# A change to a kernel

A Trainium2 kernel in raw Bass. Each change is traced through the code before it is run; then its result is given, and at the end why.

## The inputs

From the reference program:

~~~python
D_MODEL = 1024
BATCH = 1
SEQ = 1024
DEPTH = 2
N_META = 16
HEAD_DIM = 128
HA = 4
HB = 4
DA = HA * HEAD_DIM
DB = HB * HEAD_DIM
CONV_WIDTH = 4
CHUNK = 64
Q_BLOCK = 128
W_IN_COLS = 4 * DA + 2 * HA + 3 * DB
SSM_WIDTH = D_MODEL
GROUP = 16
N_GROUPS = SSM_WIDTH // GROUP
STATE = 64
D_FF = int(math.ceil(8 * D_MODEL / 3 / 256)) * 256
N_EVEN = (DEPTH + 1) // 2
N_ODD = DEPTH // 2
EPS = 1e-6
kernel_name = "hybrid_deltanet_stickbreak_s5_trunk"
~~~

The reference program's inputs, by name, type and shape:

~~~text
x: float32 [1, 1024, 1024]
meta_tokens: float32 [16, 1024]
norm_mix_pre: float32 [2, 1024]
norm_mix_post: float32 [2, 1024]
norm_ffn_pre: float32 [2, 1024]
norm_ffn_post: float32 [2, 1024]
ffn_w_gate: float32 [2, 1024, 2816]
ffn_w_up: float32 [2, 1024, 2816]
ffn_w_down: float32 [2, 2816, 1024]
hyb_w_in: float32 [1, 1024, 3592]
hyb_conv_w: float32 [1, 4, 1536]
dn_a_log: float32 [1, 4]
dn_dt_bias: float32 [1, 4]
dn_out_norm: float32 [1, 128]
hyb_w_out: float32 [1, 1024, 1024]
ssm_w_in: float32 [1, 1024, 1024]
ssm_lambda_re: float32 [1, 64, 64]
ssm_lambda_im: float32 [1, 64, 64]
ssm_log_step: float32 [1, 64]
ssm_b_re: float32 [1, 64, 64, 16]
ssm_b_im: float32 [1, 64, 64, 16]
ssm_c_re: float32 [1, 64, 16, 64]
ssm_c_im: float32 [1, 64, 16, 64]
ssm_d: float32 [1, 1024]
ssm_w_glu: float32 [1, 1024, 2048]
~~~

## The kernel

This version passes the check below. Parts that the changes do not touch are left out, as marked.

~~~python
from contextlib import ExitStack
import numpy as np
import concourse.bass as bass
from concourse import mybir
F32 = mybir.dt.float32
F32R = mybir.dt.float32r
I32 = mybir.dt.int32
ALU = mybir.AluOpType
ACT = mybir.ActivationFunctionType
P = 128
N_META, SEQ, D = 16, 1024, 1024
T = N_META + SEQ
KT = D // P
HEADS = 4
HD = 128
# ... lines 16 to 25 left out
DQ, DK, DV, DZ, SQ, SK, SV = 0, 4, 8, 12, 16, 20, 24
N_PROJ = 28
FIRST_FILLED = 20
# ... lines 29 to 32 left out
G_CH, STATE, CH = 16, 64, 8
N_GROUPS = D // G_CH
# ... lines 35 to 39 left out
GPT = 8
# ... lines 41 to 60 left out
HB = P // 2
S_LRE, S_LIM, S_LOG, S_BRE, S_BIM, S_CRE, S_CIM, S_D = 0, 32, 64, 96, 608, 1120, 1632, 2144
# ... lines 63 to 65 left out
B_BC, B_PHB, B_PHA, B_PR, B_MAG8, B_D = 0, 256, 384, 456, 528, 532
# ... lines 67 to 76 left out
GROUPS_BEFORE = {"gates": 0, "in_proj": 3, "w_out_a": 87, "w_out_b": 93, "ssm_in": 111, "glu_a": 135, "glu_b": 147}
# ... lines 78 to 87 left out
GATE_DVE = 3
# ... lines 89 to 253 left out
def trunk(nc, xT, wstream, small_in, const_in, s5_in, outT):
    with ExitStack() as ctx:
# ... lines 256 to 266 left out
        x_hi = sb("x_hi", [P, KT, T], F32R)
# ... lines 268 to 295 left out
        bank = [psum[:, i, :] for i in range(8)]
# ... lines 297 to 309 left out
        up_bank, fill_bank = bank[1], bank[2]
# ... lines 311 to 314 left out
        zeros_written = sem("zeros_written")
        x_ready = sem("x_ready")
        group_done = sem("group_done")
        group_free = sem("group_free")
# ... lines 319 to 328 left out
        gate_dve = sem("gate_dve")
# ... lines 330 to 334 left out
        proj_stored = [sem(f"proj_stored{i}") for i in range(2)]
# ... lines 336 to 353 left out
        s5 = {k: sem("s5_" + k) for k in (
            "params", "act", "angles", "tables", "tab_stored", "t_stored",
            "tab_loaded", "mag8_loaded", "m8", "m", "win_t", "win", "k", "k_sb", "k_stored", "set_stored",
            "win_loaded0", "win_loaded1", "win_loaded2", "win_loaded3", "a_loaded0", "a_loaded1", "b_loaded0", "b_loaded1",
            "u_loaded0", "u_loaded1", "u_loaded2", "u_loaded3",
            "v", "v_read", "x", "y", "y_sb", "y_stored", "y_loaded", "gelu", "hi", "lo")}
# ... lines 360 to 408 left out
        def _(sp):
# ... lines 410 to 418 left out
            def load_u(m):
                if m >= U_BUFS:
                    sp.wait_ge(s5["y"], m - U_BUFS + 1)
                if m < 4:
                    sp.wait_ge(u_stored[m], 16 * 2)
                else:
                    sp.wait_ge(u_moved[m % 2], 16 * (m // 2 - 1))
                sp.dma_start(s5_u_in[m % U_BUFS].rearrange("p g j -> p (g j)"),
                             s5_u[m].rearrange("t (c g) j -> (t c) (g j)", g=GPT)).then_inc(s5[f"u_loaded{m % U_BUFS}"], 16)
            def load_y(m):
                sp.wait_ge(s5["y_stored"], 16 * (m + 2))
                sp.wait_ge(s5["gelu"], m + 1)
                sp.dma_start(z["yh"].rearrange("p (r j) -> p r j", r=CH),
                             s5_y[m].rearrange("(r c) (g j) -> (c g) r j", r=CH, g=GPT)
                             ).then_inc(s5["y_loaded"], 16)
            def copy_toeplitz(m):
                sp.wait_ge(s5["k_stored"], (m + 2) * (16 * CH))
                for t in range(CH):
                    sp.dma_start(s5_set[m][t * G_CH:t * G_CH + G_CH, A_TOEPLITZ:N_SET_ALL].rearrange("c (g w) -> c g w", g=GPT),
                                 s5_k[:, m, :, t * G_CH:t * G_CH + P]).then_inc(s5["t_stored"], 16)
            def s5_first_loads(m):
                load_phases(m)
                load_out_weights(m, m)
                load_u(m)
            def s5_tile(m):
                s = m % 2
                if m + 4 < KT:
                    sp.wait_ge(s5["v"], m + 1)
                    load_win(m + 4)
                if m + 2 < KT:
                    sp.wait_ge(s5["x"], m + 1)
                    load_phases(m + 2)
                if m:
                    load_y(m - 1)
                if m and m + 3 < KT:
                    load_u(m + 3)
                if m + 2 < KT:
                    sp.wait_ge(s5["y"], m + 1)
                    load_out_weights(m + 2, s)
            sp.dma_start(const[:, 0:2 * P], const_in[:, 0:2 * P]).then_inc(params_loaded, 16)
            sp.dma_start(small[:], small_in).then_inc(params_loaded, 16)
# ... lines 460 to 462 left out
            for at, end in ((C_INCL, C_LEVEL), (C_SEL, N_CONST_USED)):
                sp.dma_start(const[:, at:end], const_in[:, at:end]).then_inc(zeros_written, 16)
            masks = lambda x: x.rearrange("p (l c) -> p l c", c=P)
            for half, r in enumerate(half_rows):
                cols = slice(HB * half, HB * half + HB)
                at, end = C_LEVEL, C_LEVEL + P * (LEVELS - 1)
                sp.dma_start(masks(const[r, at:end])[:, :, 0:HB], masks(const_in[r, at:end])[:, :, cols]
                             ).then_inc(zeros_written, 16)
                sp.dma_start(const[r, end:end + HB], const_in[r, C_ID:C_ID + P][:, cols]).then_inc(zeros_written, 16)
            def by_channel(name, slab):
                return slab.rearrange("(g c) w -> c g w", g=GPT) if name[0:3] == "glu" else slab
            for name, count, slots in STREAM:
# ... lines 475 to 510 left out
                elif name == "ffn0":
                    with sp.Fori(0, TOEPLITZ_LAG) as i:
                        load(i)
                    sp.wait_ge(zeros_written, 16 * 11)
# ... lines 515 to 574 left out
        def _(pe):
# ... lines 576 to 582 left out
            def tile_groups(name, i, group0, js=None):
                _, slots = slots_of(name)
                for j, slot in list(enumerate(slots))[js or slice(None)]:
                    pe.wait_ge(split_done, split_value(name, i, j))
                    for c, cut in enumerate(CUTS):
                        g = group0 + (i * len(slots) + j) * len(CUTS) + c
                        pe.wait_ge(group_free, g + 1)
# ... lines 590 to 609 left out
            def cut_groups(name, i, group0, c, js):
                _, slots = slots_of(name)
                for j in js:
                    pe.wait_ge(split_done, split_value(name, i, j))
                    pe.wait_ge(group_free, group0 + len(slots) * c + j + 1)
# ... lines 615 to 766 left out
            b_p, b_up, b_t, b_s0, b_s1, b_x, b_y, b_z = (
# ... lines 768 to 867 left out
            def dn_vn(n):
# ... lines 869 to 871 left out
                heads(lambda h, hs: mm(b_s1[:, hs], w["u"][:, hs], w["vt"][:, hs], start=True, stop=True)).then_inc(dn["vn"], 1)
# ... lines 873 to 889 left out
            def dn_o_turn(n):
                pe.wait_ge(dn["o_norm"], n + 1)
                heads(lambda h, hs: pe.transpose(b_s0[:, hs], v[n % 2]["vt"][:, hs], ident)).then_inc(dn["o_t"], 1)
# ... lines 893 to 989 left out
            pe.wait_ge(group_free, 6 + GATE_GROUPS + len(CUTS) * N_PROJ)
# ... lines 991 to 1001 left out
            pe.wait_ge(sk["o_lo"], HEADS * BLOCKS)
# ... lines 1003 to 1012 left out
            def ssm_piece(i, c, tiles=range(4)):
                for j in tiles:
                    pe.wait_ge(split_done, split_value("ssm_in", i, j))
                    g = GROUPS_BEFORE["ssm_in"] + 12 * i + 4 * c + j
                    pe.wait_ge(group_free, g + 1)
                    if (i, j) == (0, 0):
                        halved_gemm(bank[4 * c % 6], 0, CUTS[c], 6 + c).then_inc(group_done, 1)
                        continue
                    for k in range(KT):
                        last = gemm(bank[(4 * c + j) % 6], j, k, k, CUTS[c], k == 0, k == KT - 1)
                    last.then_inc(group_done, 1)
            def ssm_late(hs):
                for h in hs:
                    j, c = divmod(h, 3)
                    if c == 0:
                        pe.wait_ge(split_done, split_value("ssm_in", 1, j))
                    if h > 1:
                        pe.wait_ge(group_free, 6 + GROUPS_BEFORE["ssm_in"] + 12 + h - 1)
                    for k in range(KT):
                        last = gemm(bank[6 + h % 2], j, k, k, CUTS[c], k == 0, k == KT - 1)
                    last.then_inc(group_done, 1)
            ssm_piece(0, 0, (0, 1))
            norm_sum(2, 1, 1)
# ... lines 1036 to 1044 stand in the diff
                win = z["win"][m % 4]
                pe.wait_ge(s5[f"win_loaded{m % 4}"], 16 * (m // 4 + 1))
                pe.wait_ge(s5[f"u_loaded{m % U_BUFS}"], (m // U_BUFS + 1) * 16)
                pe.wait_ge(s5["v_read"], m + 1)
                for part in range(2):
                    for q in range(QP):
                        for b in range(2):
                            r = slice(STATE * b, STATE * b + STATE)
                            o = bank[q][r, part * NJ:part * NJ + NJ]
                            last = mm(o, win[part][:, q, r], s5_u_in[m % U_BUFS][:, 2 * q + b, :], start=True, stop=True)
                last.then_inc(s5["v"], 1)
            def s5_outputs(m):
                s, turn = m % 2, m // 2
                w = z["sets"][s]
                half = [slice(STATE * b, STATE * b + STATE) for b in range(2)]
                pe.wait_ge(s5[f"b_loaded{s}"], (turn + 1) * 16)
                pe.wait_ge(s5["y_sb"], m + 1)
                js = slice(FIRST_Y, NJ)
                for q in range(QP):
                    o = [bank[4 + b][:, q * NY:q * NY + NY] for b in range(2)]
                    for b in range(2):
                        mm(o[b], w["t"][:, 2 * q + b, :], s5_u_in[m % U_BUFS][:, 2 * q + b, js], start=True, stop=False)
                    if q == 0:
                        pe.wait_ge(s5["x"], m + 1)
                    for b in range(2):
                        mm(o[b], w["wout"][0][half[b], q, :], z["x"][0][half[b], q, js], start=False, stop=False)
                    for b in range(2):
                        last = mm(o[b], w["wout"][1][half[b], q, :], z["x"][1][half[b], q, js], start=False, stop=True)
                last.then_inc(s5["y"], 1)
            def glu_steps(items, ks):
                for t in items:
                    for v in range(2):
                        j = 2 * (t // 3) + v
                        if ks.start == 0:
                            pe.wait_ge(split_done, split_value("glu_a", 0, j))
                        for k in ks:
                            pe.wait_ge(s5["lo"], k + 1)
                            last = gemm(glu_bank(t, v), slots_of("glu_a")[1][j], k, k, LATE_CUTS[t % 3], k == 0, k == KT - 1)
                        if ks.stop == KT:
                            last.then_inc(group_done, 1)
            ssm_late((0,))
            pe.wait_ge(group_free, 6 + GROUPS_BEFORE["ssm_in"] + 12)
            s5_states(0)
            ssm_late((1, 2))
            s5_states(1)
            ssm_late((3, 4))
            s5_outputs(0)
            s5_states(2)
            ssm_late((5, 6))
            s5_outputs(1)
            s5_states(3)
# ... lines 1096 to 1112 stand in the diff
            glu_steps((0, 1, 2), range(7, 8))
            for t in range(3, 5):
                glu_groups("glu_a", 0, t, t // 3, t % 3)
            glu_steps((5,), range(7, 8))
# ... lines 1117 to 1131 left out
        def _(act):
# ... lines 1133 to 1137 left out
            def norm_load(r, c):
                a, n = cuts_of(r)[c]
                if r == 4 and c == 2:
                    act.wait_ge(nm_stored[0], 16 * 7)
                elif r == 0:
                    pass
                elif c == 2:
                    act.wait_ge(x_ready, 2 * (3 * r + 1))
                elif r > 0:
                    act.wait_ge(x_ready, 2 * (3 * (r - 1) + (3 if c == 0 else 2)))
                act.dma_start(nv["h"][c % 2][:, :, 0:n], stream_in[r][:, :, a:a + n]).then_inc(nm_loaded[c % 2], 16)
            def norm_square(r, c, m):
# ... lines 1150 to 1159 left out
                for half in range(2):
                    ks = slice(4 * half, 4 * half + 4)
                    if r and not m:
                        act.wait_ge(*acc_complete(r, c, half))
                    elif r:
                        act.wait_ge(nm_resid, 2 * (3 * (r - 1) + c) + half + 1)
                    A(sq[half][:, :, 0:n], x[:, ks], ACT.Square).then_inc(nm_square, 1)
            def norm_root(r, c, m):
# ... lines 1168 to 1174 left out
                A(rs, rs, ACT.Exp, scale=-0.5).then_inc(nm_root, 1)
# ... lines 1176 to 1183 left out
            def norm_high(r, c):
                a, n = cuts_of(r)[c]
                h = first_h[c] if r == 0 else nv["h"][c % 2]
                for half in range(2):
                    ks = slice(4 * half, 4 * half + 4)
                    act.wait_ge(nm_normed, 2 * (3 * r + c) + half + 1)
                    A(x_hi[:, ks, a:a + n], h[:, ks, 0:n], ACT.Copy).then_inc(nm_high, 1)
            norm_load(0, 0)
            act.wait_ge(eps_ready, 3)
            for _i in range(6):
                act.sem_inc(group_free, 1)
            for i in range(2):
                act.sem_inc(proj_stored[i], 16)
# ... lines 1197 to 1207 left out
            early = s5_tables(carve, S5_EARLY_AT)
            act.wait_ge(x_ready, 6)
            act.dma_start(early["par"], s5_in).then_inc(s5["params"], 16)
# ... lines 1211 to 1215 left out
            act.wait_ge(gate_dve, 1)
            for c, (a, n) in enumerate(CUTS):
# ... lines 1218 to 1220 left out
                A(ga[0:4, at:at + n], bank[3 + c][0:4, 0:n], ACT.Identity, bias=small[0:4, DT_BIAS:DT_BIAS + 1]
                  ).then_inc(group_free, 1)
            cb, ct, po = conv_views(carve)
            def proj_store(u, s):
                act.dma_start(proj[u][:, FRONT:T_ROWS], po[s % 2]).then_inc(proj_stored[s % 2], 16)
            def conv_tiles(i):
                for s in range(4):
                    u = 4 * i + s
                    par = s % 2
                    act.wait_ge(conv_done, u + 1)
                    for c, (a, n) in enumerate(CUTS):
                        act.wait_ge(group_done, GATE_GROUPS + 3 * u + c + 1)
                        A(cb[par][:, 3 + a:3 + a + n], bank[(3 * s + c) % 6][:, 0:n], ACT.Copy).then_inc(group_free, 1)
                    act.wait_ge(conv_done, u + 3)
                    act.wait_ge(proj_stored[par], (2 * i + s // 2 + 1) * 16)
                    A(po[par], ct[par], ACT.Silu).then_inc(proj_out, 1)
                    act.wait_ge(proj_out, u + 3)
                    proj_store(u, s)
            def plain_tiles(tiles, func, scale=1.0):
                for u in tiles:
                    i, s = divmod(u, 4)
                    par = s % 2
                    act.wait_ge(proj_stored[par], (2 * i + s // 2 + 1) * 16)
                    for c, (a, n) in enumerate(CUTS):
                        act.wait_ge(group_done, GATE_GROUPS + 3 * u + c + 1)
                        last = A(po[par][:, a:a + n], bank[(3 * s + c) % 6][:, 0:n], func, scale=scale)
                        last.then_inc(group_free, 1)
                    act.wait_ge(group_free, 6 + GATE_GROUPS + 3 * u + 3)
# ... lines 1249 to 1254 stand in the diff
            ch(A(gb[0:4, tokens], ga[0:4, tokens], ACT.Abs))
            ch.sync()
# ... lines 1257 to 1262 stand in the diff
                              zeros.rearrange("p (a t) -> p a t", a=1).to_broadcast([P, 4, FRONT])
                              ).then_inc(zeros_written, 16)
            no_lag = (LAGS - CH) * G_CH
# ... lines 1266 to 1310 stand in the diff
                    act.wait_ge(dn["qk_raw"], n - 1)
                    act.wait_ge(dn["qd"], n - 1)
                for m, x in ((DK, "k"), (DQ, "q"), (DV, "v")):
                    act.dma_start(h4(w[x]), proj[m:m + 4, :, n * P:n * P + P].rearrange("m p t -> p m t")
                                  ).then_inc(dn[f"qkv_loaded{n % 2}"], 16)
            def dn_load_z(n):
                if n > 1:
# ... lines 1318 to 1323 stand in the diff
                u = FIRST_FILLED + tile
                g = GATE_GROUPS + 3 * u + c
                if c == 0 and tile > 1:
                    act.wait_ge(proj_stored[u % 2], 16 * (1 + u // 2))
                act.wait_ge(group_done, g + 1)
                A(filled_out[u % 2][:, a:a + n], (bank[c] if tile == 0 else fill_bank)[:, 0:n], ACT.Copy
                  ).then_inc(group_free, 1)
                if c == len(CUTS) - 1:
                    act.wait_ge(group_free, 6 + g + 1)
                    act.dma_start(proj[u][:, FRONT:T_ROWS], filled_out[u % 2]).then_inc(proj_stored[u % 2], 16)
# ... lines 1334 to 1347 stand in the diff
                A(v[r], v[n % 2][x], ACT.Square).then_inc(dn["squares"], 1)
            def dn_square_k(n):
# ... lines 1350 to 1352 left out
            def dn_ln_k(n):
                act.wait_ge(dn["sums"], 2 * n + 1)
                ch(A(v["rk"], b_x, ACT.Ln, bias=eps_col))
            def dn_exp_k(n):
                ch.sync()
                A(v["rk"], v["rk"], ACT.Exp, scale=-0.5).then_inc(dn["rk"], 1)
            def dn_ln_q(n):
                act.wait_ge(dn["sums"], 2 * n + 2)
                ch(A(v["rq"], b_x, ACT.Ln, scale=float(HD), bias=sb_eps[:, 1:2]))
            def dn_exp_q(n):
                ch.sync()
                A(v["rq"], v["rq"], ACT.Exp, scale=-0.5).then_inc(dn["rq"], 1)
            def dn_decay(n):
                w = v[n % 2]
                act.wait_ge(dn["expo"], n + 1)
                A(w["lt"], w["lt"], ACT.Exp).then_inc(dn["decay"], 1)
                A(w["ecol"], w["ecol"], ACT.Exp).then_inc(dn["ecol"], 1)
            def dn_eg(n):
                act.wait_ge(dn["expo"], n + 1)
                A(v[n % 2]["eg"], b_y, ACT.Exp).then_inc(dn["eg"], 1)
            def dn_vt(n):
# ... lines 1374 to 1376 left out
                A(v[n % 2]["vt"], b_z, ACT.Copy).then_inc(dn["vt"], 1)
            def dn_p_sb(n, lev):
                act.wait_ge(dn["p"], level_event(n, lev) + 1)
                r = half_rows[1] if lev == LEVELS - 1 else slice(0, P)
                A(v[n % 2]["p"][r], blocks2(b_p)[r], ACT.Copy).then_inc(dn["p_sb"], 1)
                filled_evac_at(n, lev)
            def dn_vn_sb(n):
                act.wait_ge(dn["vn"], n + 1)
                A(v[n % 2]["t2"], b_s1, ACT.Copy).then_inc(dn["vn_sb"], 1)
            def dn_o_scale(n):
                w = v[n % 2]
                act.wait_ge(dn["o"], n + 1)
                for h in range(HEADS):
                    hs = slice(h * P, h * P + P)
                    last = A(w["vt"][:, hs], b_s0[:, hs], ACT.Square, accum_out=w["ss"][:, h:h + 1])
                ch(last)
                ch.sync()
                ch(A(w["ss"], w["ss"], ACT.Ln, scale=1.0 / HD, bias=eps_col))
                ch.sync()
                A(w["ss"], w["ss"], ACT.Exp, scale=-0.5).then_inc(dn["o_scale"], 1)
            def dn_high(half):
# ... lines 1398 to 1403 stand in the diff
            dn_exp_k(0)
            dn_eg(0)
# ... lines 1406 to 1463 left out
            act.wait_ge(proj_stored[0], 16 * (1 + N_PROJ // 2))
            act.wait_ge(proj_stored[1], 16 * (N_PROJ // 2))
# ... lines 1466 to 1504 left out
            def sb_high(g):
                q0, nq, _ = query_block(g % BLOCKS)
                act.wait_ge(sk["o"], g + 1)
                A(x_hi[:, HEADS + g // BLOCKS, q0:q0 + nq], bank[6 + g % 2][:, 0:nq], ACT.Copy).then_inc(sk["o_hi"], 1)
# ... lines 1509 to 1511 left out
            for g in range(HEADS * BLOCKS):
                sb_evac(g)
                if g + 2 < HEADS * BLOCKS:
                    sb_gates(g + 2)
                    if (g + 2) % BLOCKS == BLOCKS - 1 and g // BLOCKS < HEADS - 2:
                        act.wait_ge(proj_stored[1], 16 * (1 + N_PROJ // 2))
# ... lines 1518 to 1523 left out
            act.wait_ge(sk["o_lo"], HEADS * BLOCKS)
            norm_load(1, 0)
            norm_load(1, 1)
            def w_out_a():
                for s in range(2):
                    for c, (a, n) in enumerate(CUTS):
                        act.wait_ge(group_done, GROUPS_BEFORE["w_out_a"] + 3 * s + c + 1)
                        A(acc[:, s, a:a + n], bank[3 * s + c][:, 0:n], ACT.Copy).then_inc(group_free, 1)
            def w_out_b(c, js):
                a, n = CUTS[c]
                for j in js:
                    act.wait_ge(group_done, GROUPS_BEFORE["w_out_b"] + 6 * c + j + 1)
                    A(acc[:, 2 + j, a:a + n], bank[j][:, 0:n], ACT.Copy).then_inc(group_free, 1)
# ... lines 1537 to 1561 left out
            def ffn(layer, r):
                base = layer * PAIRS
                gate, f = ffn_views(carve)
                def step(i, st, first=False):
# ... lines 1566 to 1569 left out
                    A(gate[st % 2][:, 0:n], bank[2 * (st % 2)][:, 0:n], ACT.Silu).then_inc(silu_done, 1)
# ... lines 1571 to 1573 left out
                    A(act_hi[:, st % 2, a:a + n], f[st % 2][:, 0:n], ACT.Copy).then_inc(act_high, 1)
# ... lines 1575 to 1578 left out
                def build_win(m, part):
# ... lines 1580 to 1582 left out
                    A(zb["win"][part].rearrange("p q s -> p (q s)"), bank[7], ACT.Copy).then_inc(s5["win"], 1)
# ... lines 1584 to 1637 left out
                if r + 1 == 4:
                    norm_store(4, 0)
                    norm_square(4, 1, 0)
                    norm_load(4, 2)
# ... lines 1642 to 1650 left out
                norm_root(r + 1, 0, 1)
                norm_square(r + 1, 1, 0)
# ... lines 1653 to 1659 stand in the diff
            ffn(0, 1)
            z = s5_views(carve)
            def ssm_evac(i, c, js):
                a, n = CUTS[c]
                for j in js:
                    g = GROUPS_BEFORE["ssm_in"] + 4 * c + j
                    act.wait_ge(group_done, g + 1)
                    A(u_third(j, c), bank[(4 * c + j) % 6][:, 0:n].rearrange("p (j s) -> p j s", s=CH),
                      ACT.Copy).then_inc(group_free, 1)
                    if c == 2:
                        act.wait_ge(group_free, 6 + g + 1)
                        act.dma_start(s5_u[j].rearrange("s c j -> c s j"), u_steps(j)).then_inc(u_stored[j], 16)
            def ssm_late_evac(hs):
                for h in hs:
                    j, c = divmod(h, 3)
                    a, n = CUTS[c]
                    g = GROUPS_BEFORE["ssm_in"] + 12 + h
                    if c == 0 and j > 1:
                        act.wait_ge(u_moved[j % 2], 16)
                    act.wait_ge(group_done, g + 1)
                    A(u_third(4 + j, c), bank[6 + h % 2][:, 0:n].rearrange("p (j s) -> p j s", s=CH),
                      ACT.Copy).then_inc(group_free, 1)
                    if c == 2:
# ... lines 1683 to 1701 stand in the diff
                A(z["m8"][m % 2][:, :, 1:NJ], z["mag8"][:, m].rearrange("p (q o) -> p q o", o=1)
                  .to_broadcast([P, QP, NJ - 1]), ACT.Copy).then_inc(s5["m8"], 1)
            ssm_evac(0, 2, range(4))
# ... lines 1705 to 1710 left out
            def s5_out(m):
                if m + 2 < KT:
                    s5_decays(m + 2)
                act.wait_ge(s5["y"], m + 1)
                act.wait_ge(s5["y_stored"], m * 16 + 16)
                A(z["y"].rearrange("p (q b) j -> p b q j", b=2), psum[:, 4:6, :].rearrange("p b (q j) -> p b q j", q=QP),
                  ACT.Copy).then_inc(s5["y_sb"], 1)
                act.wait_ge(s5["y_sb"], m + 2)
                act.dma_start(s5_y[m], z["y"].rearrange("p g j -> p (g j)")).then_inc(s5["y_stored"], 16)
            def s5_gelu(m):
                act.wait_ge(s5["y_loaded"], (m + 1) * 16)
                if m > 1:
                    act.wait_ge(s5["lo"], m - 1)
                A(gelu_out[m % 2].rearrange("p (j s) -> p s j", s=CH),
                  z["yh"].rearrange("p (r j) -> p r j", r=CH)[:, ::-1, :], ACT.Gelu_apprx_tanh).then_inc(s5["gelu"], 1)
            def s5_high(m):
                act.wait_ge(s5["gelu"], m + 2)
                A(x_hi[:, m, N_META:T], gelu_out[m % 2], ACT.Copy).then_inc(s5["hi"], 1)
            ssm_late_evac(range(0, 5))
            for i in range(4):
                act.wait_ge(u_stored[i], 16 * 2)
# ... lines 1732 to 1747 stand in the diff
                s5_high(m - 1)
            s5_gelu(KT - 1)
            s5_high(KT - 1)
            gate, _f = ffn_views(carve)
            act.wait_ge(s5["lo"], KT)
            norm_load(3, 0)
            norm_load(3, 1)
            def glu_sigmoid(items):
                for t in items:
                    n = LATE_CUTS[t % 3 if t < 15 else (t - 15) // 3][1]
                    act.wait_ge(group_done, GROUPS_BEFORE["glu_a"] + 2 * t + 2)
# ... lines 1759 to 1785 left out
        def _(dve):
# ... lines 1787 to 1806 left out
            def norm_pre(r, c):
# ... lines 1808 to 1811 left out
                for k in range(KT):
                    at = pre_w[r] + k
                    last = V.scalar_tensor_tensor(out=h[:, k, 0:n], in0=h[:, k, 0:n], scalar=small[:, at:at + 1],
# ... lines 1815 to 1824 stand in the diff
                                    ).then_inc(x_ready, 1)
            V.memset(sb_eps[:, 0:1], EPS).then_inc(eps_ready, 1)
            V.memset(sb_eps[:, 1:2], EPS * HD).then_inc(eps_ready, 1)
# ... lines 1828 to 1836 left out
            V.memset(gb, 0.0).then_inc(gate_dve, 1)
# ... lines 1838 to 1840 left out
            norm_low(0, 0)
            norm_low(0, 1)
# ... lines 1843 to 1852 left out
            with dve.Fori(0, 3) as i:
                ch.enter(i, 0, 12)
                for s in range(4):
                    u, par = 4 * i + s, s % 2
                    dve.wait_ge(group_free, 6 + GATE_GROUPS + 3 * u + 3)
# ... lines 1858 to 1872 left out
            V.reciprocal(rows[32:36, tokens], rows[32:36, tokens]).then_inc(gate_dve, 1)
# ... lines 1874 to 1878 left out
            V.tensor_tensor_scan(rows[0:4, :], keep[0:4, :], ga[0:4, :], 0.0, mul, add).then_inc(gate_dve, 1)
# ... lines 1880 to 1890 left out
            def s5_early():
                z = s5_tables(carve, S5_EARLY_AT)
                par = z["par"]
# ... lines 1894 to 1975 left out
                dve.sem_inc(s5["tables"], 1)
            s5_early()
            v = dn_views(carve)
            b_p, b_up, b_t, b_s0, b_s1, b_x, b_y, b_z = (
# ... lines 1980 to 1991 left out
            def dn_expo(n):
# ... lines 1993 to 1997 left out
                V.tensor_tensor(w["ecol"], h4(b_y)[:, :, P - 1], v["cols"][:, n, 0:HEADS], sub).then_inc(dn["expo"], 1)
# ... lines 1999 to 2002 left out
            def dn_beta(n):
# ... lines 2004 to 2009 left out
                V.tensor_tensor(w["kb"], w["k"], b_z, mul).then_inc(dn["kq"], 1)
            def dn_kd(n):
# ... lines 2012 to 2018 left out
                V.tensor_tensor(w["kd_off"][low], b4[low, :, HB:P], lt[low, :, HB:P], mul).then_inc(dn["kd"], 1)
# ... lines 2020 to 2051 left out
            def dn_qk(n):
                w = v[n % 2]
                dve.wait_ge(dn["qk_raw"], n + 1)
                V.tensor_tensor(w["qk"], b_y, w["lt"], mul).then_inc(dn["qk"], 1)
# ... lines 2056 to 2062 left out
            def dn_sub(n, lev):
# ... lines 2064 to 2067 left out
                if lev == LEVELS - 1:
                    V.tensor_scalar(h4(w["u"])[low, :, HB:P], blocks2(b_up)[low], -1.0, None, mul).then_inc(dn["u_new"], 1)
                    return
                if lev < min(end, LEVELS - 2):
                    V.tensor_tensor(w["x"], w["x"], blocks2(b_up), sub).then_inc(dn["x_new"], 1)
# ... lines 2073 to 2075 left out
                if end > lev:
                    V.tensor_tensor(w["x"][low], w["x"][low], blocks2(b_up)[low], sub).then_inc(dn["x_new"], 1)
# ... lines 2078 to 2084 left out
            def dn_rhs(n):
# ... lines 2086 to 2088 left out
                V.tensor_tensor(w["vt"], w["vt"], b_s0, sub).then_inc(dn["rhs"], 1)
# ... lines 2090 to 2112 left out
            def dn_low(half):
                heads2 = slice(2 * half, 2 * half + 2)
                dve.wait_ge(dn["o_hi"], half + 1)
# ... lines 2116 to 2196 left out
            def sb_low(g):
                q0, nq, _ = query_block(g % BLOCKS)
                dve.wait_ge(sk["o_hi"], g + 1)
                V.tensor_tensor(x_lo[:, HEADS + g // BLOCKS, q0:q0 + nq], bank[6 + g % 2][:, 0:nq],
                                x_hi[:, HEADS + g // BLOCKS, q0:q0 + nq].bitcast(F32), sub).then_inc(sk["o_lo"], 1)
            sb_weights(0)
            sb_weights(1)
            for g in range(HEADS * BLOCKS):
                if g + 2 < HEADS * BLOCKS:
# ... lines 2206 to 2209 left out
            for c in range(2):
                norm_post(1, c)
                norm_pre(1, c)
                norm_low(1, c)
            def ffn(layer, r):
                base = layer * PAIRS
                gate, f = ffn_views(carve)
                def step(i, st):
# ... lines 2218 to 2220 left out
                    V.tensor_tensor(f[st % 2][:, 0:n], gate[st % 2][:, 0:n], bank[2 * (st % 2) + 1][:, 0:n], mul
                                    ).then_inc(act_f32, 1)
# ... lines 2223 to 2231 stand in the diff
                        last.then_inc(down_free, 1)
                end = PAIRS - 1
# ... lines 2234 to 2238 left out
                norm_low(r, 2)
                for st in (3, 4, 5):
                    step(0, st)
                for c in range(3):
                    add_down(0, c, True)
# ... lines 2244 to 2262 left out
                else:
                    with dve.Fori(1, end - 1) as i:
                        for st in range(6):
                            step(i, st)
                        for c in range(3):
                            add_down(i, c)
                for st in range(6):
                    step(end - 1, st)
                add_down(end - 1, 0)
                add_down(end - 1, 1)
                step(end, 0)
                step(end, 1)
                add_down(end - 1, 2)
                step(end, 2)
                add_down(end, 0)
# ... lines 2278 to 2280 left out
                add_down(end, 1)
                if r + 1 == 4:
                    step(end, 5)
                    add_down(end, 2)
                    norm_post(4, 1)
                    norm_post(4, 2)
# ... lines 2287 to 2294 stand in the diff
            bre, bim, cre, cim = (tab[:, B_BC + 64 * i:B_BC + 64 * i + 64].rearrange("p (q c) -> p q c", c=G_CH)
                                  for i in range(4))
# ... lines 2297 to 2309 left out
            halves = [slice(STATE * b, STATE * b + STATE) for b in range(2)]
# ... lines 2311 to 2323 left out
            def build_phases(m):
                o4 = lambda x: x.rearrange("p q (a b) -> p q a b", b=16)
                cmul(o4(zb["ph"][0]), o4(zb["ph"][1]), by_a[0], by_a[1], by_b[0], by_b[1], t576[0], t576[1])
                d3 = tab[:, B_D:B_D + GPT].rearrange("p (g c) -> p g c", c=1).to_broadcast([P, GPT, G_CH])
                lag0 = ident[:, P - G_CH:P].rearrange("p (g c) -> p g c", g=1).to_broadcast([P, GPT, G_CH])
                tt(zb["dd"], d3, lag0, mul)
                ch.sync()
            def build_k(m):
# ... lines 2332 to 2334 left out
                ch.sync()
# ... lines 2336 to 2343 stand in the diff
            for part in range(2):
                ch(V.memset(z["x"][part][:, :, 0:1], 0.0))
                ch(V.memset(z["m8"][part][:, :, 0:1], 0.0))
            ch.sync()
            def s5_scan(m):
# ... lines 2349 to 2374 left out
                ch.sync()
                tt(x, x, turned, add)
                ch.sync()
                dve.sem_inc(s5["x"], 1)
            gelu_out = [z["yg"], z["yg_odd"]]
            LOWS_BEHIND = {4: (0,), 5: (1,), 6: (2, 3), 7: (4, 5, 6, 7)}
            def s5_low(m):
                dve.wait_ge(s5["hi"], m + 1)
                V.tensor_tensor(x_lo[:, m, N_META:T], gelu_out[m % 2], x_hi[:, m, N_META:T].bitcast(F32), sub).then_inc(s5["lo"], 1)
            dve.sem_inc(s5["v_read"], 1)
            for m in range(KT):
                s5_scan(m)
                for done in LOWS_BEHIND.get(m, ()):
# ... lines 2388 to 2460 left out
    s5 = np.concatenate([
        pairs(f["ssm_lambda_re"][0]), pairs(f["ssm_lambda_im"][0]),
        pairs(np.repeat(f["ssm_log_step"][0][:, None], STATE, axis=1)),
        pairs(f["ssm_b_re"][0]).reshape(P, -1), pairs(f["ssm_b_im"][0]).reshape(P, -1),
        pairs(f["ssm_c_re"][0].swapaxes(1, 2)).reshape(P, -1), pairs(f["ssm_c_im"][0].swapaxes(1, 2)).reshape(P, -1),
        d_rows],
# ... lines 2467 to 2479 left out
~~~

## The check

Each version is built for the chip and then run in the instruction-level simulator with its race detector on. The run must end, and the outputs must be finite and agree with the reference within bounds. A version can fail by a data race, a semaphore race, a deadlock, NaN or inf, wrong values, a read of memory that it has not written, or a refusal by the build. The simulator fills memory that was never written with NaN and refuses most reads of bytes that still belong to an earlier tile. The race detector takes semaphore waits and drains, with what follows from them, as order. Queue order serves between TensorE's matmuls and transposes, except in the row-tile case below; on another engine it does not order a compute instruction's write after an earlier compute instruction's read, whatever the distance. It also counts as data races, when nothing orders them, two engines on one PSUM bank and 32-partition quadrant, reads included; two matmuls from different row tiles of one tiling mode into one bank and quadrant; and two Pool instructions in which different Q7 cores both read or both write the same 16 partitions, the cores being counted from each operand's start partition. A wait on an engine's compute instruction covers its earlier compute instructions. Most reads of SBUF or PSUM bytes last written under another tensor's name are refused, padding included.

## Change 1, to the kernel above

~~~diff
--- before.py
+++ after.py
@@ -1036,9 +1036,9 @@
             ssm_piece(0, 0, (2,))
             norm_sum(2, 2, 0)
             ssm_piece(0, 0, (3,))
-            ssm_piece(0, 1, (0, 1, 2))
+            ssm_piece(0, 1, (0,))
             norm_sum(2, 2, 1)
-            ssm_piece(0, 1, (3,))
+            ssm_piece(0, 1, (1, 2, 3))
             ssm_piece(0, 2)
             z = s5_views(carve)
             def s5_states(m):
@@ -1096,17 +1096,23 @@
             ssm_late((7, 8))
             s5_outputs(2)
             s5_states(4)
-            ssm_late((9, 10, 11))
+            ssm_late((9,))
             s5_outputs(3)
-            for m in range(4, KT - 1):
-                s5_states(m + 1)
-                s5_outputs(m)
+            ssm_late((10,))
+            s5_states(5)
+            ssm_late((11,))
+            s5_outputs(4)
+            s5_states(6)
+            s5_outputs(5)
+            pe.wait_ge(group_free, 6 + GROUPS_BEFORE["glu_a"])
+            glu_steps((2,), range(0, 2))
+            s5_states(7)
+            s5_outputs(6)
+            glu_steps((2,), range(2, 4))
             pe.wait_ge(s5["v_read"], KT + 1)
             glu_steps((0, 1), range(0, 4))
             s5_outputs(KT - 1)
-            glu_steps((0, 1), range(4, 6))
-            pe.wait_ge(group_free, 6 + GROUPS_BEFORE["glu_a"])
-            glu_steps((2,), range(0, 6))
+            glu_steps((0, 1, 2), range(4, 6))
             pe.wait_ge(s5["y_sb"], KT + 1)
             glu_steps((5,), range(0, 6))
             glu_steps((0, 1, 2, 5), range(6, 7))
@@ -1249,6 +1255,7 @@
                     proj_store(u, s)
             with act.Fori(0, 3) as i:
                 conv_tiles(i)
+            plain_tiles((DZ,), ACT.Silu)
             nc.scalar.preload_act_table_set("natural_log_exp_and_others")
             act.wait_ge(group_free, 6 + GATE_GROUPS)
             tokens = slice(FRONT, T_ROWS)
@@ -1257,6 +1264,9 @@
             ch(A(gb[0:4, tokens], gb[0:4, tokens], ACT.Exp, scale=-1.0))
             ch.sync()
             A(gb[0:4, tokens], gb[0:4, tokens], ACT.Ln, bias=1.0).then_inc(gate_act, 1)
+            act.wait_ge(s5["params"], 16)
+            A(early["dt"], early["par"][:, S_LOG:S_LOG + 32], ACT.Exp).then_inc(s5["act"], 1)
+            plain_tiles((DZ + 1,), ACT.Silu)
             zeros = carve(18300, FRONT)
             for g in range(4):
                 act.dma_start(proj[4 * g:4 * g + 4, :, 0:FRONT].rearrange("m p t -> p m t"),
@@ -1266,45 +1276,34 @@
             act.dma_start(s5_k.rearrange("c m g w -> c (m g) w")[:, :, CH * G_CH:LAGS * G_CH],
                           zeros[0:G_CH, 0:no_lag].rearrange("p (a t) -> p a t", a=1).to_broadcast([G_CH, KT * GPT, no_lag])
                           ).then_inc(zeros_written, 16)
-            act.wait_ge(s5["params"], 16)
             def by_tile(x):
                 return x.rearrange("p (m w) -> p m w", m=KT)
             def tab_store(at, x, size):
                 act.dma_start(s5_tab[:, 0:KT, at:at + size], by_tile(x)).then_inc(s5["tab_stored"], 16)
             tab_store(B_BC + 128, early["par"][:, S_CRE:S_CRE + 512], 64)
+            plain_tiles((DZ + 2,), ACT.Silu)
             tab_store(B_BC + 192, early["par"][:, S_CIM:S_CIM + 512], 64)
-            tab_store(B_D, early["par"][:, S_D:S_D + N_GROUPS], GPT)
-            A(early["dt"], early["par"][:, S_LOG:S_LOG + 32], ACT.Exp).then_inc(s5["act"], 1)
-            plain_tiles((DZ, DZ + 1), ACT.Silu)
             act.wait_ge(s5["angles"], 1)
             A(early["mag"], early["lr"], ACT.Exp)
             A(early["mag8"], early["lr"], ACT.Exp, scale=float(CH))
             A(early["sin"], early["ang"], ACT.Sin)
             A(early["half"], early["ang"], ACT.Sin, scale=0.5).then_inc(s5["act"], 1)
-            plain_tiles((DZ + 2, DZ + 3), ACT.Silu)
+            plain_tiles((DZ + 3,), ACT.Silu)
             act.wait_ge(s5["act"], 2)
             tab_store(B_MAG8, early["mag8"], QP)
-            plain_tiles((SQ, SQ + 1), ACT.Copy, HD ** -0.5)
-            act.wait_ge(s5["tables"], 1)
+            plain_tiles((SQ,), ACT.Copy, HD ** -0.5)
+            tab_store(B_D, early["par"][:, S_D:S_D + N_GROUPS], GPT)
+            plain_tiles((SQ + 1,), ACT.Copy, HD ** -0.5)
             def store_turns(i, names):
                 for x, at, size in names:
                     tab_store(at + QP * size * i, early[x][i].rearrange("p q s -> p (q s)"), QP * size)
             turn_tables = (("ph_b", B_PHB, 16), ("ph_a", B_PHA, 9), ("pr", B_PR, 9))
+            act.wait_ge(s5["tables"], 1)
             tab_store(B_BC, early["par"][:, S_BRE:S_BRE + 512], 64)
             tab_store(B_BC + 64, early["par"][:, S_BIM:S_BIM + 512], 64)
             act.dma_start(s5_tab[:, KT, :], early["par"][:, 0:N_TAB]).then_inc(s5["tab_stored"], 16)
             store_turns(0, turn_tables)
-            plain_tiles((SQ + 2,), ACT.Copy, HD ** -0.5)
-            store_turns(1, turn_tables)
-            plain_tiles((SQ + 3,), ACT.Copy, HD ** -0.5)
             v = dn_views(carve)
-            b_p, b_up, b_t, b_s0, b_s1, b_x, b_y, b_z = (
-                bank[0], up_bank[:, 0:HEADS * HB], up_bank[:, HEADS * HB:2 * HEADS * HB], *bank[3:8])
-            nc.scalar.preload_act_table_set("natural_log_exp_and_others")
-            for i in range(2):
-                act.wait_ge(proj_stored[i], 16 * (1 + FIRST_FILLED // 2))
-            act.wait_ge(s5["tab_stored"], 16 * 13)
-            act.wait_ge(zeros_written, 16 * 11)
             def dn_load(n):
                 w = v[n % 2]
                 if n > 1:
@@ -1318,6 +1317,20 @@
                     act.wait_ge(dn["o_gated"], n - 1)
                 act.dma_start(h4(v[n % 2]["z"]), proj[DZ:DZ + 4, :, n * P:n * P + P].rearrange("m p t -> p m t")
                               ).then_inc(dn[f"z_loaded{n % 2}"], 16)
+            plain_tiles((SQ + 2,), ACT.Copy, HD ** -0.5)
+            act.wait_ge(gate_dve, GATE_DVE)
+            act.wait_ge(zeros_written, 16 * 11)
+            for i in range(2):
+                act.wait_ge(proj_stored[i], 16 * (1 + (DZ + 4) // 2))
+            dn_load(0)
+            dn_load_z(0)
+            store_turns(1, turn_tables)
+            plain_tiles((SQ + 3,), ACT.Copy, HD ** -0.5)
+            b_p, b_up, b_t, b_s0, b_s1, b_x, b_y, b_z = (
+                bank[0], up_bank[:, 0:HEADS * HB], up_bank[:, HEADS * HB:2 * HEADS * HB], *bank[3:8])
+            nc.scalar.preload_act_table_set("natural_log_exp_and_others")
+            for i in range(2):
+                act.wait_ge(proj_stored[i], 16 * (1 + FIRST_FILLED // 2))
             def filled_evac(group):
                 tile, c = divmod(group, len(CUTS))
                 a, n = CUTS[c]
@@ -1334,14 +1347,9 @@
             def filled_evac_at(n, lev):
                 if n and lev in (1, 4):
                     filled_evac(len(CUTS) + 2 + 2 * (n - 1) + lev // 4)
-            act.wait_ge(gate_dve, GATE_DVE)
-            for n in range(2):
-                dn_load(n)
             act.wait_ge(cols_done, 1)
             A(v["cols"][:, 0:8, :], bank[6].rearrange("p (a b) -> p a b", b=64)[:, :, 0:HEADS], ACT.Copy)
             A(v["cols"][:, 8, :], bank[7][:, 0:HEADS], ACT.Copy).then_inc(cols_ready, 1)
-            for n in range(2):
-                dn_load_z(n)
             def dn_square(n, x, r, used):
                 act.wait_ge(dn[f"qkv_loaded{n % 2}"], 48 * (n // 2 + 1))
                 act.wait_ge(dn[used], n)
@@ -1398,6 +1406,9 @@
                 A(x_hi[:, 2 * half:2 * half + 2, :], dn_result[half], ACT.Copy).then_inc(dn["o_hi"], 1)
             dn_square_k(0)
             dn_square_q(0)
+            act.wait_ge(s5["tab_stored"], 16 * 13)
+            dn_load(1)
+            dn_load_z(1)
             for group in range(len(CUTS)):
                 filled_evac(group)
             dn_ln_k(0)
@@ -1653,7 +1664,6 @@
                 norm_high(r + 1, 0)
                 step(end, 5)
                 norm_root(r + 1, 1, 0)
-                norm_load(r + 1, 2)
                 norm_square(r + 1, 1, 1)
                 norm_store(r + 1, 1)
             act.sem_inc(down_done, 1)
@@ -1683,19 +1693,20 @@
                         act.wait_ge(group_free, 6 + g + 1)
                         act.dma_start(s5_u[4 + j].rearrange("s c j -> c s j"), u_steps(4 + j)).then_inc(u_moved[j % 2], 16)
             ssm_evac(0, 0, (0, 1))
+            norm_load(2, 2)
             norm_root(2, 1, 1)
             norm_square(2, 2, 0)
             ssm_evac(0, 0, (2,))
             norm_high(2, 1)
             norm_root(2, 2, 0)
             ssm_evac(0, 0, (3,))
-            ssm_evac(0, 1, (0,))
             norm_square(2, 2, 1)
             norm_store(2, 2)
-            ssm_evac(0, 1, (1, 2))
+            ssm_evac(0, 1, (0,))
             norm_root(2, 2, 1)
-            ssm_evac(0, 1, (3,))
+            ssm_evac(0, 1, (1,))
             norm_high(2, 2)
+            ssm_evac(0, 1, (2, 3))
             def s5_decays(m):
                 if m > 1:
                     act.wait_ge(s5["x"], m - 1)
@@ -1732,16 +1743,18 @@
             s5_out(0)
             ssm_late_evac(range(5, 7))
             s5_out(1)
+            s5_gelu(0)
             ssm_late_evac(range(7, 9))
-            s5_gelu(0)
+            s5_high(0)
             s5_out(2)
-            ssm_late_evac(range(9, 12))
-            s5_out(3)
-            s5_high(0)
             s5_gelu(1)
             s5_high(1)
+            ssm_late_evac((9,))
+            s5_out(3)
+            ssm_late_evac((10,))
             s5_gelu(2)
             s5_high(2)
+            ssm_late_evac((11,))
             for m in range(4, KT):
                 s5_out(m)
                 s5_gelu(m - 1)
@@ -1815,10 +1828,10 @@
                                                   in1=rr, op0=mul, op1=mul)
                     if k % 4 == 3:
                         last.then_inc(nm_normed, 1)
-            def norm_low(r, c):
+            def norm_low(r, c, halves=(0, 1)):
                 a, n = cuts_of(r)[c]
                 h = first_h[c] if r == 0 else nv["h"][c % 2]
-                for half in range(2):
+                for half in halves:
                     ks = slice(4 * half, 4 * half + 4)
                     dve.wait_ge(nm_high, 2 * (3 * r + c) + half + 1)
                     V.tensor_tensor(x_lo[:, ks, a:a + n], h[:, ks, 0:n], x_hi[:, ks, a:a + n].bitcast(F32), sub
@@ -2223,9 +2236,9 @@
                     dve.wait_ge(act_high, at + 1)
                     V.tensor_tensor(act_lo[:, st % 2, a:a + n], f[st % 2][:, 0:n],
                                     act_hi[:, st % 2, a:a + n].bitcast(F32), sub).then_inc(act_ready, 1)
-                def add_down(i, c, first=False):
+                def add_down(i, c, first=False, tiles=range(KT)):
                     a, n = cuts_of(r)[c]
-                    for m in range(KT):
+                    for m in tiles:
                         dve.wait_ge(down_done, (base + i) * 24 + 8 * c + m + 2)
                         o, src = acc[:, m, a:a + n], bank[4 + (8 * c + m) % DOWN_BANKS][:, 0:n]
                         last = V.tensor_copy(o, src) if first else V.tensor_tensor(o, o, src, add)
@@ -2287,8 +2300,11 @@
                     return
                 norm_pre(r + 1, 0)
                 step(end, 5)
-                norm_low(r + 1, 0)
-                add_down(end, 2)
+                add_down(end, 2, tiles=range(0, 3))
+                norm_low(r + 1, 0, (0,))
+                add_down(end, 2, tiles=range(3, 6))
+                norm_low(r + 1, 0, (1,))
+                add_down(end, 2, tiles=range(6, KT))
                 norm_post(r + 1, 1)
             zb = s5_build_views(carve, A1)
             tab = zb["tab"]
@@ -2336,8 +2352,8 @@
                 dve.sem_inc(s5["k_sb"], 1)
             ffn(0, 1)
             norm_pre(2, 1)
+            norm_low(2, 1)
             norm_post(2, 2)
-            norm_low(2, 1)
             norm_pre(2, 2)
             norm_low(2, 2)
             z = s5_views(carve)
~~~

### Trace

1. The diff, hunk by hunk.
 - PE: `ssm_piece(0, 1, ...)` is split as (0,) then (1, 2, 3) around `norm_sum(2, 2, 1)`; banks 4, 5, 0, 1.
 - PE: `ssm_late((9, 10, 11))` is spread among `s5_outputs(3)`, `s5_states(5)` and `s5_outputs(4)`; GLU item 2 starts earlier.
 - ACT: the `plain_tiles` calls, S5 table stores and the Exp of `early["dt"]` are interleaved differently.
 - ACT: `dn_load(0)` and `dn_load_z(0)` are issued earlier, load 1 later; the `tab_stored` wait moves.
 - ACT: `norm_load(2, 2)` moves behind `ssm_evac(0, 0, (0, 1))`; the evacuations around it are reordered.
 - ACT: `s5_gelu(0)`, `s5_high(0)`, `s5_gelu(1)`, `s5_high(1)`, `s5_gelu(2)` and `s5_high(2)` move forward relative to `ssm_late_evac` of 9, 10 and 11; buffers `x_hi`, `gelu_out`.
 - DVE: `norm_low` gains `halves`, `add_down` gains `tiles`; `norm_low(2, 0)` is interleaved with `add_down(end, 2)`, and `norm_low(2, 1)` precedes `norm_post(2, 2)`.

2. PE ssm pieces. Can the new split deadlock? For j=0, c=1 the call is `halved_gemm(bank[4 * c % 6], 0, CUTS[c], 6 + c)`, on bank 4; its body is left out, its argument points at norm item 7. `norm_low(2, 1)` waits for `norm_high(2, 1)`, which ACT issues before `norm_root(2, 2, 0)`. Then `norm_sum(2, 2, 1)` needs `norm_square(2, 2, 1)`, which ACT now issues before `ssm_evac(0, 1, (0,))`. For j=2, g = base+6 and `group_free` must reach base+7, that is base+1 evacuations; group base+0 is evacuated far earlier. No cycle appears.

3. DVE order there. `norm_low(2, 1)` now precedes `norm_post(2, 2)`. The latter wants the root from `norm_root(2, 2, 0)`, which ACT issues after `norm_high(2, 1)`, and `norm_high(2, 1)` wants only `norm_pre(2, 1)`. The chain runs forward.

4. `norm_load(2, 2)` waits `x_ready` at 2*(3*2+1) = 14. Six increments come from r=0, six from r=1, two from `norm_low(2, 0)`: 14. The half split still gives `nm_high` waits of 13 and 14 and one increment each. It is reachable before the load, because the DVE issues both halves inside `add_down(end, 2)` and ACT has already issued `norm_high(2, 0)`.

5. `add_down` with ranges 0-2, 3-5 and 6-7 covers all eight m in order. The wait is `8 * c + m + 2` and `last.then_inc(down_free, 1)` sits inside the loop, so the counts are unchanged.

6. The ACT table part. `tab_stored` increments: C tables 2, MAG8 1, D 1, B tables 2, the KT row 1, turns 3 + 3 = 13, matching `16 * 13`. `s5["act"]` is raised by dt first and by half second, as before. For `dn_load(0)`, `proj_stored[i]` must reach 16*(1+8) on each parity, covering 16 tiles up to DZ+3, and DQ, DK, DV and DZ are those tiles. Whether the slot-0 buffers overlap the early tables still being stored depends on the views, which are left out; nothing printed decides it.

7. Late S5, deadlock side. `s5_gelu(2)` waits `lo` at 1, which the DVE raises after `s5_scan(4)`. The x buffers that scan refills are read by `s5_outputs(3)`. PE issues `ssm_late((9,))` (needs evacuations 0-7) and `s5_outputs(3)` (needs `y_sb` at 4, given by `s5_out(2)`), both before anything ACT withholds. `load_y(2)` stands in `s5_tile(3)` and needs v and x at 4. So ACT is not stuck.

8. Early GLU. `glu_steps((2,), range(0, 2))` needs `lo` at 1 and 2; lows 0 and 1 follow scans 4 and 5, and highs 0 and 1 are already issued. The range 2-4 needs lows 2 and 3 after scan 6, and `s5_high(3)` comes in the ACT trip m=4. The wait at `6 + GROUPS_BEFORE["glu_a"]` covers all ssm evacuations before it. Reachable.

9. Late S5, data side. Who still reads `x_hi` when `s5_high(0)` writes it? The write is `A(x_hi[:, m, N_META:T], gelu_out[m % 2], ACT.Copy)`, all of tile 0 from column 16 on, and its only wait is `s5["gelu"]` at m + 2. The GLU shows that `gemm(..., k, k, ...)` takes k-tile k of that buffer: it waits `s5["lo"]` at k + 1 before each k. `ssm_late(h)` calls `gemm(bank[6 + h % 2], j, k, k, CUTS[c], ...)` for every k from 0 to 7, so groups 9, 10 and 11 each read k-tile 0 as the normalized SSM input.

10. The previous order. ACT ran `ssm_late_evac(range(9, 12))` and then `s5_out(3)` before `s5_high(0)`. The evacuation of h=11 waits `group_done` at base+24, so all twelve late groups had finished reading before tile 0 was overwritten. That wait was the guard.

11. The new order. ACT runs `ssm_late_evac(range(7, 9))` and then `s5_high(0)`. The last `group_done` waited for covers h=8. Does another wait order group 9 first? `s5_gelu(0)` waits `y_loaded` at 16, from `load_y(0)`, which needs `y_stored` 32 and, in `s5_tile(1)`, v and x at 2; `s5_out(1)` needs y at 2. All of these come from PE work issued before `ssm_late((7, 8))`. PE issues `ssm_late((9,))` later, after `s5_outputs(2)` and `s5_states(4)`.

12. Does group 9 at least wait for the write? For h=9 it needs `group_free` at 6+base+12+8, eight late evacuations, reached with h=7. `s5_high(0)` comes after h=8. Before group 9, `s5_outputs(2)` wants `y_sb` from `s5_out(1)`, also ahead of the write; `s5_states(4)` wants `v_read` and loads, none of them raised by `s5_high(0)`. The write of `x_hi[:, 0]` and the read in group 9 are unordered both ways. CUTS splits the T columns and the write covers 16 to T, so every cut overlaps it.

13. Group 11 waits for the evacuation of h=9, which ACT issues behind `s5_high(0)` and `s5_high(1)`. It therefore multiplies GELU outputs instead of the SSM input in k-tiles 0 and 1. The Trainium skill's overview states that engines run in parallel and synchronize only through semaphores, so PE's queue gives no protection from ACT.

14. Weighing. Pieces, norms, `add_down` and the table counts close; the `dn_load(0)` overlap stays undecided by the printed lines. The unordered ACT write against the PE read of `x_hi` tile 0 is there on every schedule and should be met first by the race detector; wrong values in groups 10 and 11 would follow. The forecast is a data race.

Verdict before the run: it fails with a data race (chance of passing: 5 in 100).

### Result

The version failed with a data race.

~~~text
RaceCondition: Single-core race (core 0)
READ(x_hi) without proper synchronization with prior op WRITE(x_hi) which is Activation instruction #977, but this READ is only synchronized with Activation instructions through #974.
Prior Instruction I-13954 : ACT Activation wait:S[s5_gelu]>=2 out=[dt.float32r@x_hi_set+16:[[8320, 128], [1, 1024]]] in=[dt.float32@area_set+2048:[[19264, 128], [1, 1024]], 0, 1, 0] func=ActivationFunctionType.Copy  update:S[s5_hi]++1
Current Instruction I-8471 :  PE Matmult wait:S[group_free]>=137 out=[dt.float32@psum_set+3584:[[4096, 128], [1, 352]]] in=[dt.float32r@x_hi_set:[[8320, 128], [1, 352]], dt.float32r@w_hi_set+3072:[[6144, 128], [1, 128]]] start_tensor_calc=True stop_tensor_calc=False tile_size=(128, 128) tile_position=(0, 0) 
~~~

## Trying a fix

Steps 9 to 12 found it: the WRITE, #977 with `wait:S[s5_gelu]>=2`, is `s5_high(0)`; the READ at `group_free` 137 = 6 + 111 + 12 + 8 is group 9. All three early highs must follow `ssm_late_evac((11,))`; `s5_gelu(2)` follows because it waits for low 0.

~~~diff
--- before.py
+++ after.py
@@ -1746,14 +1746,14 @@
             s5_gelu(0)
             ssm_late_evac(range(7, 9))
-            s5_high(0)
             s5_out(2)
             s5_gelu(1)
-            s5_high(1)
             ssm_late_evac((9,))
             s5_out(3)
             ssm_late_evac((10,))
+            ssm_late_evac((11,))
+            s5_high(0)
+            s5_high(1)
             s5_gelu(2)
             s5_high(2)
-            ssm_late_evac((11,))
             for m in range(4, KT):
                 s5_out(m)
~~~

The evacuation of group 11 waits for the last late read, so every high follows it. PE reaches group 11 through `s5_states(5)`, whose `v_read` likely comes from `s5_scan(4)`, ahead of the low that waits for high 0; no cycle shows. Gelus 0 and 1 use separate buffers, and gelu 2 still waits for `lo` at 1. The earlier `s5_gelu(1)` may meet an overlap in a left-out view; a pass is likelier than not. Chance of passing: 77 in 100.

The patched version passed the check.

The run confirms that the patched order passes the check; it was not run on a chip. The patch cures the fault. It gives up the early placement of `s5_high(0)`, `s5_high(1)`, `s5_gelu(2)` and `s5_high(2)` among the late evacuations, and keeps `s5_gelu(0)` and `s5_gelu(1)` early. The forecast guessed at the left-out body of `s5_scan` and at a left-out view; the change's other hunks were not tested alone.

## Why change 1 failed

The deciding rule is the check's: between two engines, semaphore waits and drains, with what follows from them, are what counts as order. The kernel before the change was protected by `ssm_late_evac(range(9, 12))` ahead of `s5_high(0)`. A chip would be harmed as well: group 10 follows `s5_out(2)` through `y_sb` at 4, and hence always reads the overwritten tile 0 (not run on a chip).

The trace in hindsight. Step 12 decided it, with steps 10 and 11 on the lost guard and the absent indirect order. Step 13 also holds: group 11 waits for `group_free` at 139, so for the evacuation of h=9, which stood behind both highs; the patched version lacks this fault. Step 1 is inexact on the GELU moves: `s5_gelu(0)` stood ahead of evacuations 9 to 11 before the change too and passed only those of 7 and 8, and `s5_gelu(2)` and `s5_high(2)` passed only that of 11. Step 6 left the `dn_load(0)` overlap open because the views are left out; the patched version leaves those lines unchanged, so the simulator accepts them. Step 7 rested partly on the unprinted waits of `s5_scan`, and step 2 on the unprinted body of `halved_gemm`.

To carry over. When a result is written earlier into a buffer that another engine's earlier phase still reads, find which wait on the writer's queue covered the last reader, and check that the write still stands behind that wait or behind another that covers the reader.
